# A change to a kernel

A Trainium2 kernel in raw Bass. Each change is traced through the code before it is run; then its result is given, and at the end why.

## The inputs

From the reference program:

~~~python
D_MODEL = 1024
BATCH = 1
SEQ = 512
DEPTH = 1
CHUNK = 64
Q_BLOCK = 128
MEM_TOKENS = 256
D_MIX = D_MODEL
RWKV_HEAD = 64
RWKV_WIDTH = D_MIX // 2
RWKV_HEADS = RWKV_WIDTH // RWKV_HEAD
DECAY_LORA = 64
AAA_LORA = 64
GATE_LORA = 128
RWKV_COLS = 3 * RWKV_WIDTH + DECAY_LORA + AAA_LORA + GATE_LORA
GN_EPS = 64e-5
DIFF_WIDTH = D_MIX - RWKV_WIDTH
DIFF_HEADS = 4
DIFF_VDIM = DIFF_WIDTH // DIFF_HEADS
DIFF_QKDIM = DIFF_VDIM // 2
DIFF_COLS = 3 * DIFF_WIDTH
D_IN_TOTAL = RWKV_COLS + DIFF_COLS
MEM_HEADS = 4
MEM_HEAD_DIM = D_MODEL // MEM_HEADS
D_FF = 4 * D_MODEL
RMS_EPS = 1e-5
NEG_INF = -1e30
DEPTH_2 = 2
HEAD_DIM = 128
EPS = 1e-6
N_HEADS_A = 4
A_WIDTH = N_HEADS_A * HEAD_DIM
IDX_HEADS = 8
IDX_DIM = 64
IDX_TOPK_MAX = 256
N_HEADS_B = 4
GLA_DK = 64
GLA_DV = 128
GLA_GATE_RANK = 16
GLA_TAU = 16.0
B_WIDTH = N_HEADS_B * GLA_DV
N_HEADS_C = 8
C_WIDTH = N_HEADS_C * HEAD_DIM
SB_QBLOCK = 128
ROPE_THETA = 500000.0
ROPE_FRACTION = 4
D_FF_2 = 4 * D_MODEL
def setup_inputs(seed=0):
    out = dict(first_inputs(seed))
    for name, value in second_inputs(seed + 1).items():
        if name != "x":
            out[name + "_2"] = value
    return out
def setup_inputs(seed=0):
    import zlib
    import numpy as np
    out = dict(_drawn_inputs(seed))
    spreads = {}
    factors = {'a0': 2.705,
     'k_k': 2.719,
     'lnx_b': 4.222,
     'norm_mem_w': 6.081,
     'norm_src_w': 4.614,
     'gq_a_2': 8.0,
     'gk_a_2': 8.0,
     'g_gla_2': 6.909,
     'gq_c_2': 8.0,
     'gk_c_2': 8.0}
    for name, (base, spread) in spreads.items():
        noise = np.random.default_rng([zlib.crc32(name.encode()), seed]).standard_normal(out[name].shape)
        drawn = base * np.exp(spread * noise) if base else spread * noise
        out[name] = __import__('jax').numpy.asarray(drawn.astype(out[name].dtype))
    for name, factor in factors.items():
        out[name] = (out[name] * factor).astype(out[name].dtype)
    return out
~~~

## The kernel

This version passes the check below. Parts that the changes do not touch are left out, as marked.

~~~python
from contextlib import ExitStack
import math
import numpy as np
import concourse.bass as bass
from concourse import mybir
F32 = mybir.dt.float32
F32R = mybir.dt.float32r
ACT = mybir.ActivationFunctionType
ALU = mybir.AluOpType
AX = mybir.AxisListType
P = 128
S = 512
KT = 8
# ... lines 14 to 19 left out
STREAM = [("rwkv_lora", 2), ("rwkv_k", 4), ("rwkv_r", 4), ("rwkv_v", 4),
# ... lines 21 to 26 left out
          ("c_in", 24), ("out_c", 8),
          ("up2a", 16), ("down2a", 16), ("up2b", 16), ("down2b", 16)]
UNIT = {}
UNITS = 0
for _name, _n in STREAM:
# ... lines 32 to 42 stand in the diff
    CO[_name] = (N_CONST, _n)
    N_CONST += _n
VECS = [("norm_mix", 8), ("norm_mem", 8), ("norm_src", 8), ("norm_mlp", 8), ("norm_final", 8),
# ... lines 46 to 57 left out
def constants():
# ... lines 59 to 64 left out
    put("ident", np.eye(P))
    put("ones", np.ones((P, P)))
    put("bd_ones", (row // 64 == col // 64) * 1.0)
# ... lines 68 to 107 left out
        self.sems, self.own, self.n, self.latest = sems, own, {}, None
    def inc(self, name=None):
        name = name or self.own
        self.n[name] = self.n.get(name, 0) + 1
        self.latest = (self.sems[name], self.n[name])
        return self.sems[name], 1
def build(nc, x_d, mem_d, w_d, c_d, v_d, out_d, stop=None):
    ctx = ExitStack()
    with ctx:
        def sb(name, shape):
            return ctx.enter_context(nc.sbuf_tensor(name, shape, F32))
# ... lines 119 to 124 left out
        H = sb("H", [P, KT, S])
        HN, (HNR,) = sb_both("HN", [P, KT, S])
        W = sb("W", [P, RING, KT * P])
        WH = ctx.enter_context(nc.sbuf_tensor("WH", [P, 2, KT * P], F32R))
        WL = ctx.enter_context(nc.sbuf_tensor("WL", [P, 2, KT * P], F32R))
        NA = 61
        AR, AR_PARTS = sb_both("AR", [P, NA, S])
        C = sb("C", [P, N_CONST])
# ... lines 133 to 139 stand in the diff
                 "sc_mm", "sc_max", "sc_exp", "prob", "tr_mm", "tr_ev", "pv_mm", "o_ev",
                 "on_sq", "on_mm", "on_rs", "on_out",
                 "ch_in", "ch_tr", "ch_trev", "ch_aq", "ch_aqev", "ch_t0", "ch_t0ev", "lv_x", "lv_xev", "lv_y", "lv_yev",
                 "w1_mm", "w1_ev", "kv_mm", "g_ev", "sa_mm", "sa_ev", "gu_mm", "y_mm", "y_ev",
                 "gn_in", "gn_mm", "gn_c", "gn_sq", "gn_rs", "mix_out",
                 "relu", "mlp_a",
                 "rope_mm", "rope_ev", "iw_tr", "iw_ev", "gate_mm", "gate_in", "gate_ln", "gb_ready", "idx_mm", "idx_r", "idx_acc",
                 "a_sq", "a_mm", "a_rs", "a_sc", "lv_d", "lv_e", "lv_in", "lvl_mm", "lvl_ev", "att",
# ... lines 148 to 153 stand in the diff
            return C[:, o + a:o + (n if b is None else b)]
        def vec(name, a=0, b=None):
            o, n = VO[name]
# ... lines 157 to 159 left out
        flat = AR[:, :, :].rearrange("p a n -> p (a n)")
# ... lines 161 to 163 left out
        SIG, CS, AG, KK, BON, GT = (AR[:, a:a + 4, :] for a in (15, 19, 23, 27, 31, 35))
        TMP = AR[:, 39:41, :]
        DQ, DK, DV = (AR[:, a:a + 4, :] for a in (41, 45, 49))
        SQ, ACC, LN, RS = AR[:, 48:56, :], AR[:, 56, :], AR[:, 57, :], AR[:, 58, :]
        PR1, PR2, PT, OSQ, OLN = AR[:, 53:55, :], AR[:, 55:57, :], AR[:, 57:59, :], AR[:, 59, :], AR[:, 60, :]
        def arr(a, b):
            return AR_PARTS[a // PART][:, a % PART:a % PART + b - a, :]
        MAH, MAL, RL = arr(0, 16), arr(16, 32), AR[:, 59:61, :]
        STEPS = {"diff": [(h, t) for h in range(4) for t in range(TT)],
                 "mem": [(h, t) for h in range(4) for t in range(TT)],
                 "A": [(h, t) for t in range(TT) for h in range(4)],
                 "C": [(h, t) for h in range(8) for t in range(TT)]}
        MAPS = {"diff": 2, "mem": 1, "A": 1, "C": 0}
# ... lines 177 to 194 left out
        def pk(a, n=1, w=None):
            return AR[:, a:a + n, :].rearrange("p a (h n) -> p (a h) n", n=w)
        AQ, BQ = pk(41, 4, 256), pk(45, 4, 256)
        TI, UI, XI = pk(49, 2, 128), pk(51, 2, 128), pk(53, 2, 128)
# ... lines 199 to 203 left out
        mview = AR[:, 0:8, :].rearrange("p a (b m) -> p (a b) m", m=MEM)
        MT, MN = mview[:, 0:8, :], mview[:, 8:16, :]
        MK = AR[:, 8:12, :].rearrange("p a (b m) -> p (a b) m", m=MEM)
# ... lines 207 to 213 stand in the diff
                  "oab": range(18, 26), "mlp1": range(40, 48), "c": range(48, 56), "oc": range(8, 16),
                  "mlp2": range(40, 48)}
        SPLIT_NO = {name: n for n, name in enumerate(SPLITS)}
        def x_full(x, k):
            return MN[:, k, :] if x == "src" else MO[:, k, :] if x == "mo" else CQ[:, k, :] if x == "oc" else HN[:, k, :]
# ... lines 219 to 225 stand in the diff
        GQ, GK, GV, OG = AR[:, 18:20, :], AR[:, 20:22, :], AR[:, 22:26, :], AR[:, 26:30, :]
        SCORE, RLU, T1 = AR[:, 30:34, :], AR[:, 35:37, :], AR[:, 37, :]
        WORK, EQ = AR[:, 35, :], AR[:, 36, :]
        SQA, RA, GB = AR[:, 38:40, :], AR[:, 40:42, :], AR[:, 42:44, :]
        GE = [AR[:, 44:46, :], AR[:, 46:48, :]]
        GQE, GKE, ATT = AR[:, 48:50, :], AR[:, 50:52, :], AR[:, 52:56, :]
        GEB, GED = AR[:, 0:2, :], AR[:, 2:4, :]
        GKT = AR[:, 38:40, :].rearrange("p a (t n) -> p (a t) n", n=256)
        GSH = AR[:, 40:42, :].rearrange("p a (t n) -> p (a t) n", n=256)
        GSQ = AR[:, 44:48, :]
        APR, APT = AR[:, 35:37, :], AR[:, 38:40, :]
# ... lines 237 to 240 left out
        VT = {"diff": 0, "mem": 4, "ab": 12, "c": 20}
# ... lines 242 to 248 left out
        CQ, CK, CV = AR[:, 0:8, :], AR[:, 8:16, :], AR[:, 16:24, :]
        CL, CN, CPR = (AR[:, a:a + 4, :] for a in (24, 28, 32))
        CR, CSQ, CRS = (AR[:, a:a + 2, :] for a in (36, 38, 40))
        CPT = AR[:, 42:46, :]
        C_ROUNDS = range(-4, 19)
        def PT_of(name):
            return {"diff": PT, "mem": MPT, "A": APT}[name]
# ... lines 256 to 264 stand in the diff
                    sp.dma_start(W[:, j, :], w_d[bass.ds(i * RING + j, 1), :, :].rearrange("a p n -> p (a n)"))\
                        .then_inc(slot_loaded[j], 16)
            for k in range(KT):
                sp.wait_ge(sems["norm_h"], RES[None] + k + 1)
                sp.dma_start(out_d[:, k, :], H[:, k, :]).then_inc(sems["stored"], 16)
            sp.wait_ge(sems["stored"], 16 * KT)
        @block.gpsimd
        def _(pool):
            def split_unit(i, j):
                pool.wait_ge(slot_loaded[j % RING], 16 * (BODY // RING * i + (j // RING + 1)))
                if not isinstance(i, int) or j >= 2:
                    pool.wait_ge(sems["w_used"], BODY * i + (j - 1))
                w = W[:, j % RING, :]
                pool.tensor_tensor(WH[:, j % 2, :], w, ones, ALU.mult).then_inc(sems["w_round"], 1)
                pool.wait_ge(sems["w_round"], BODY * i + (j + 1))
                pool.tensor_tensor(WL[:, j % 2, :], w, WH[:, j % 2, :].bitcast(F32), ALU.subtract)\
                    .then_inc(sems["w_split"], 1)
            ones = cst("ones", 0, 1).to_broadcast([P, KT * P])
            pool.wait_ge(sems["c_in"], 16)
# ... lines 284 to 289 left out
        def _(act):
            A = Count(sems, "act_step")
            ends = [0]
            def end_stage():
                ends[0] += 1
                act.drain().then_inc(sems["stage"], 1)
                act.wait_ge(sems["stage"], 3 * ends[0])
            def f(out, in_, func, **k):
                return act.activation(out, in_, func, **k)
            def rstd(n, eps, w=S):
                act.wait_ge(sems["norm_ms"], n + 1)
                f(LN[:, 0:w], PB[4][:, 0:w], ACT.Ln, scale=1.0 / 1024, bias=sc(eps)).then_inc(*A.inc())
                act.wait_ge(*A.latest)
                f(RS[:, 0:w], LN[:, 0:w], ACT.Exp, scale=-0.5).then_inc(*A.inc("norm_rs"))
            def round_x(x, norm=None):
                for k in range(KT):
                    if norm is not None:
                        act.wait_ge(sems["norm_out"], norm * KT + k + 1)
                    f(x_hi(x, k), x_full(x, k), ACT.Copy).then_inc(*A.inc("x_hi"))
# ... lines 309 to 320 stand in the diff
            f(LAME, PB[7][:, 0:2], ACT.Exp).then_inc(*A.inc("lam_exp"))
            round_x("mix", N_MIX)
            for m in range(14):
                used("rwkv_lora", m)
                f(PX[:, m, 1:PW], PB[m % 4][:, :], ACT.Copy).then_inc(*A.inc("ev_act"))
# ... lines 326 to 335 left out
            for p in range(4):
                act.wait_ge(sems["prep_mm"], 8 + p + 1)
                f(GT[:, p, :], PB[4 + p][:, :], ACT.Copy).then_inc(*A.inc("prep_act"))
            for m in range(4):
                used("diff_q", m)
                f(DQ[:, m, :], PB[(14 + m) % 4][:, :], ACT.Copy, scale=0.125).then_inc(*A.inc("ev_act"))
# ... lines 342 to 345 left out
            for p in range(4):
                f(CS[:, p, :], CS[:, p, :], ACT.Exp, scale=-0.5, bias=sc("kkb")).then_inc(*A.inc("kk_rs"))
            for m in range(4):
                used("diff_k", m)
                f(DK[:, m, :], PB[(18 + m) % 4][:, :], ACT.Copy).then_inc(*A.inc("ev_act"))
            for p in range(4):
                act.wait_ge(sems["cs_ready"], p + 1)
                f(SIG[:, p, :], SIG[:, p, :], ACT.Exp, scale=-DEC).then_inc(*A.inc("exp_ready"))
                if p >= 2:
                    act.wait_ge(sems["exp_used"], p - 1)
                f(TMP[:, p % 2, :], CS[:, p, :], ACT.Exp, scale=DEC).then_inc(*A.inc("exp_ready"))
                f(CS[:, p, :], CS[:, p, :], ACT.Exp, scale=-DEC).then_inc(*A.inc("exp_ready"))
            for m in range(5):
                if m < 4:
                    used("diff_v", m)
                    f(DV[:, m, :], PB[(22 + m) % 4][:, :], ACT.Copy).then_inc(*A.inc("vt_ev"))
                if m:
                    act.wait_ge(sems["vt_tr"], VT["diff"] + m)
                    f(DV[:, m - 1, :], PB[4 + (m - 1) % 2][:, :], ACT.Copy).then_inc(*A.inc("ev_act"))
            def tr_evac(name, j, n, bank=0):
# ... lines 366 to 369 left out
                f(PT_of(name)[:, j % 2, 0:n * P], PB[bank][:, 0:n * P], ACT.Copy).then_inc(*A.inc("tr_ev"))
            steps = STEPS["diff"]
            for i in range(len(steps) + PIPE + 2):
# ... lines 373 to 391 left out
                if 0 <= j < len(steps) and steps[j][1] == TT - 1:
# ... lines 393 to 396 left out
                    f(OLN, PB[1][:, :], ACT.Ln, scale=1.0 / P, bias=sc("eps1")).then_inc(*A.inc())
                    act.wait_ge(*A.latest)
                    f(OLN, OLN, ACT.Exp, scale=-0.5).then_inc(*A.inc("on_rs"))
            end_stage()
            for t in range(TT):
                for n, dst in enumerate((TOKA, TOKV, TOKB, TOKK)):
                    act.wait_ge(sems["ch_tr"], 4 * t + n + 1)
                    f(dst, PB[4 + n][:, :].rearrange("p (a n) -> p a n", n=P), ACT.Copy).then_inc(*A.inc("ch_trev"))
                act.wait_ge(sems["w1_mm"], 3 * t + 1)
                f(P1, PB[4][:, :].rearrange("p (a n) -> p a n", n=P), ACT.Copy).then_inc(*A.inc("w1_ev"))
                act.wait_ge(sems["w1_mm"], 3 * t + 2)
                f(TA, PB[5][:, :].rearrange("p (a n) -> p a n", n=P), ACT.Copy).then_inc(*A.inc("w1_ev"))
                act.wait_ge(sems["w1_mm"], 3 * t + 3)
                f(W1, PB[6][:, :].rearrange("p (a n) -> p a n", n=P), ACT.Copy, scale=-1.0).then_inc(*A.inc("w1_ev"))
                act.wait_ge(sems["y_mm"], t + 1)
                f(HN[:, 0:4, tile(t)], PB[7][:, :].rearrange("p (a n) -> p a n", n=P), ACT.Copy).then_inc(*A.inc("y_ev"))
# ... lines 413 to 417 left out
            for p in range(4):
                act.wait_ge(sems["gn_mm"], 4 + p + 1)
                f(SIG[:, p, :], PB[4 + p][:, :], ACT.Ln, scale=1.0 / 64, bias=sc("gn")).then_inc(*A.inc())
            act.wait_ge(*A.latest)
            for p in range(4):
                f(SIG[:, p, :], SIG[:, p, :], ACT.Exp, scale=-0.5).then_inc(*A.inc("gn_rs"))
            end_stage()
            act.dma_start(MT, mem_d).then_inc(sems["mem_in"], 16)
            round_x("out")
            act.preload_act_table_set("natural_log")
            act.wait_ge(sems["mem_in"], 16)
# ... lines 429 to 433 left out
            for k in range(KT):
                act.wait_ge(sems["norm_h"], RES[N_MEM] + k + 1)
                f(SQ[:, k, :], H[:, k, :], ACT.Square).then_inc(*A.inc("norm_sq"))
            rstd(N_MEM, "eps1")
            round_x("mem", N_MEM)
            for m in range(8):
                used("mem_k", m)
                f(MK[:, m, :], PB[m % 4][:, 0:MEM], ACT.Copy).then_inc(*A.inc("ev_act"))
            for m in range(9):
                if m < 8:
                    used("mem_v", m)
                    f(MV[:, :, tile(m)], PB[m % 4][:, 0:MEM].rearrange("p (t n) -> p t n", t=2), ACT.Copy).then_inc(*A.inc("vt_ev"))
                if m:
# ... lines 447 to 455 stand in the diff
                if i < len(steps):
                    act.wait_ge(sems["sc_max"], b + i + 1)
# ... lines 458 to 461 left out
                if 2 <= i < len(steps) + 2:
                    tr_evac("mem", i - 2, 2)
                if i >= PIPE:
                    h, t = steps[i - PIPE]
# ... lines 466 to 471 stand in the diff
            for k in range(KT):
                act.wait_ge(sems["norm_h"], RES[N_MLP] + k + 1)
                f(SQ[:, k, :], H[:, k, :], ACT.Square).then_inc(*A.inc("norm_sq"))
# ... lines 475 to 477 left out
            def mlp(n, nxt, eps):
                for half in range(2):
                    done = 32 * n + 16 * half
                    up = UNIT[f"up{n}{'ab'[half]}"]
                    def hidden_tile(i, j):
                        act.wait_ge(sems["w_used"], i * 4 + (up + j + 1))
# ... lines 484 to 487 left out
                        act.activation(RL[:, j % 2, :], RL[:, j % 2, :], ACT.Square).then_inc(sems["hid_sq"], 1)
                        act.wait_ge(sems["hid_sq"], i * 4 + (done + j + 1))
                        hi = MAH[:, i * 4 + j, :] if isinstance(i, int) else MAH[:, bass.ds(i * 4 + j, 1), :].rearrange("p a n -> p (a n)")
                        act.activation(hi, RL[:, j % 2, :], ACT.Copy).then_inc(sems["hid_hi"], 1)
# ... lines 492 to 499 left out
                for k in range(KT):
                    act.wait_ge(sems["norm_h"], RES[nxt] + k + 1)
                    f(SQ[:, k, :], H[:, k, :], ACT.Square).then_inc(*A.inc("norm_sq"))
# ... lines 503 to 507 left out
            for k in range(KT):
                act.wait_ge(sems["norm_out"], N_FINAL * KT + k + 1)
                f(SQ[:, k, :], H[:, k, :], ACT.Square).then_inc(*A.inc("norm_sq"))
# ... lines 511 to 513 left out
            def ev2(i, out, scale=1.0, func=ACT.Copy):
                act.wait_ge(sems["w_used"], UNIT["i_q"] + i + 1)
                f(out, PB[i % 2][:, :], func, scale=scale).then_inc(*A.inc("ev_act"))
            def head_rstd(j, bank, out, done, nm, nr):
# ... lines 518 to 520 left out
                f(out, PB[bank][:, :], ACT.Ln, scale=1.0 / P, bias=sc("eps2")).then_inc(*A.inc())
                act.wait_ge(*A.latest)
                f(out, out, ACT.Exp, scale=-0.5).then_inc(*A.inc(nr))
            for i in range(30):
# ... lines 525 to 529 left out
                if 19 <= i < 27:
                    last_v = VA[:, i - 19, :] if i < 23 else GV[:, i - 23, :]
                    act.wait_ge(sems["vt_tr"], VT["ab"] + i - 18)
                    f(last_v, PB[2][:, :], ACT.Copy).then_inc(*A.inc("ev_act"))
                if 18 <= i < 26:
                    act.wait_ge(sems["w_used"], UNIT["i_q"] + i + 1)
                    f(dst, PB[i % 2][:, :], ACT.Copy).then_inc(*A.inc("vt_ev"))
# ... lines 537 to 540 left out
                if i == 7:
# ... lines 542 to 545 left out
                    f(GE[1], GE[1], ACT.Exp, scale=-1.0).then_inc(*A.inc())
                    act.wait_ge(*A.latest)
                    f(GE[1], GE[1], ACT.Ln, bias=sc("one")).then_inc(*A.inc("gate_ln"))
                if 7 <= i < 11:
                    for n in range(6 * (i - 7), 6 * (i - 7) + 6):
# ... lines 551 to 554 left out
                        f(RLU[:, n % 2, 0:w], PB[6 + n % 2][:, 0:w], ACT.Relu, scale=0.125).then_inc(*A.inc("idx_r"))
                if 10 <= i < 18:
# ... lines 557 to 559 left out
                    act.wait_ge(sems["ev_act"], EV2 + i + 1)
# ... lines 561 to 629 left out
            for r in C_ROUNDS:
# ... lines 631 to 658 left out
                if r % 2 == 0 and 0 <= hd - 1 < 8:
                    act.wait_ge(sems["vt_tr"], VT["c"] + hd)
                    f(CV[:, hd - 1, :], PB[7][:, :], ACT.Copy).then_inc(*A.inc("ev_act"))
                if r % 2 == 0 and hd < 8:
                    for c, x in enumerate((CQ, CK)):
                        act.wait_ge(sems["w_used"], UNIT["c_in"] + 3 * hd + c + 1)
                        f(x[:, hd, :], PB[2 + c][:, :], ACT.Copy).then_inc(*A.inc("ev_act"))
# ... lines 666 to 669 left out
                if r % 2 and hd < 8:
                    c_rms(0, hd)
                    act.wait_ge(sems["w_used"], UNIT["c_in"] + 3 * hd + 3)
                    f(CV[:, hd, :], PB[2][:, :], ACT.Copy).then_inc(*A.inc("vt_ev"))
                    c_rms(1, hd)
                if r >= 3:
                    h, t = steps[2 * r - 6]
                    act.wait_ge(sems["pv_mm"], b + 2 * r - 4)
                    f(CQ[:, h, t * P:(t + 2) * P], PB[1][:, 0:2 * P], ACT.Copy).then_inc(*A.inc("o_ev"))
# ... lines 679 to 681 left out
            for k in range(KT):
                act.wait_ge(sems["norm_h"], RES[N_FFN1] + k + 1)
                f(SQ[:, k, :], H[:, k, :], ACT.Square).then_inc(*A.inc("norm_sq"))
# ... lines 685 to 689 left out
        def _(dve):
            D = Count(sems, "dve_step")
            ends = [0]
            def end_stage():
                ends[0] += 1
                dve.drain().then_inc(sems["stage"], 1)
                dve.wait_ge(sems["stage"], 3 * ends[0])
            def tt(out, a, b, op):
                return dve.tensor_tensor(out, a, b, op)
# ... lines 699 to 710 left out
            def rest(x, k):
                dve.wait_ge(sems["x_hi"], SPLIT_NO[x] * KT + k + 1)
                tt(x_lo(x, k), x_full(x, k), x_hi(x, k).bitcast(F32), ALU.subtract).then_inc(*D.inc("x_lo"))
# ... lines 714 to 721 left out
            def residual(n, unit, bank, per=1):
                for k in range(KT):
                    dve.wait_ge(sems["w_used"], UNIT[unit] + per * (k + 1))
                    tt(H[:, k, :], H[:, k, :], PB[bank(k)][:, :], ALU.add).then_inc(*D.inc("norm_h"))
# ... lines 726 to 730 left out
            def mlp(n):
                for half in range(2):
                    done = 32 * n + 16 * half
                    with dve.Fori(0, 4) as i:
                        for j in range(4):
                            dve.wait_ge(sems["hid_hi"], i * 4 + (done + j + 1))
                            lo, hi = (a[:, bass.ds(i * 4 + j, 1), :].rearrange("p a n -> p (a n)") for a in (MAL, MAH))
                            tt(lo, RL[:, j % 2, :], hi.bitcast(F32), ALU.subtract).then_inc(sems["mlp_a"], 1)
                    if half == 0:
                        for k in range(KT):
                            dve.wait_ge(sems["w_used"], UNIT[f"down{n}a"] + 2 * (k + 1))
                            tt(H[:, k, :], H[:, k, :], PB[6 + k % 2][:, :], ALU.add).then_inc(*D.inc("half_h"))
                dve.wait_ge(sems["half_h"], KT * (n + 1))
            dve.memset(PX[:, :, 0:1], 0.0).then_inc(*D.inc())
            dve.wait_ge(sems["v_in"], 16)
            dve.wait_ge(sems["c_in"], 16)
            tt(LAMP, vec("lam", 0, 2), vec("lam", 2, 4), ALU.mult).then_inc(*D.inc("lam_in"))
            ts(SUBW, vec("subln"), 0.8, None, ALU.mult).then_inc(*D.inc())
# ... lines 749 to 755 stand in the diff
            dve.wait_ge(*D.latest)
            ts(NLAM, NLAM, 0.2, None, ALU.subtract).then_inc(*D.inc())
            def shift(m, name=None):
                dve.wait_ge(sems["ev_act"], m + 1)
                cur = PX[:, m, 1:PW]
                tt(TMP[:, m % 2, :], PX[:, m, 0:S], cur, ALU.subtract).then_inc(*D.inc())
# ... lines 762 to 785 left out
                ts(CS[:, p, :], PB[4 + p][:, :], 1e-24, KK_SCALE, ALU.max, ALU.mult).then_inc(*D.inc("kkln_in"))
            for p in range(4):
                dve.wait_ge(sems["kk_rs"], p + 1)
# ... lines 789 to 794 stand in the diff
                tt(SIG[:, p, :], CS[:, p, :], SIG[:, p, :], ALU.subtract).then_inc(*D.inc("cs_ready"))
            for p in range(4):
# ... lines 797 to 807 left out
            for i in range(len(steps) + PIPE + 2):
                if i < len(steps):
                    w = (steps[i][1] + 1) * P
                    dve.wait_ge(sems["sc_mm"], i + 1)
                    banks = [PB[4 + 2 * (i % 2)], PB[5 + 2 * (i % 2)]]
                    for pb in banks:
                        tt(pb[:, w - 64:w], pb[:, w - 64:w], cst("chunk_bias"), ALU.add).then_inc(*D.inc())
                    dve.wait_ge(*D.latest)
                    for m, pb in enumerate(banks):
# ... lines 817 to 840 left out
            def four(bank):
                return PB[bank][:, :].rearrange("p (a n) -> p a n", n=P)
            def heads4(x, q):
                return x[:, q::2, :]
# ... lines 845 to 847 left out
            eye = cst("ident").unsqueeze(1).to_broadcast([P, 4, P])
            for t in range(TT):
# ... lines 850 to 858 left out
                for q in range(2):
                    dve.wait_ge(sems["ch_aq"], 10 * t + 8 + q + 1)
                    tt(heads4(TI, q), four(q), pairm, ALU.mult).then_inc(*D.inc("ch_aqev"))
                dve.wait_ge(*D.latest)
                for q in range(2):
                    tt(heads4(TI, q), eye, heads4(TI, q), ALU.subtract).then_inc(*D.inc("ch_t0ev"))
                for q in range(2):
                    tt(heads4(UI, q), AQ[:, q::2, 0:P], pairt, ALU.mult).then_inc(*D.inc())
                dve.wait_ge(*D.latest)
                for q in range(2):
                    tt(heads4(UI, q), eye, heads4(UI, q), ALU.subtract).then_inc(*D.inc("ch_t0ev"))
                for l in range(5):
                    m = cst("low_mask", (l + 1) * P, (l + 2) * P).unsqueeze(1).to_broadcast([P, 4, P])
                    for q in range(2):
# ... lines 873 to 881 stand in the diff
                    g, g1 = GS[c % 3], GS[(c + 1) % 3]
                    tt(TG, g, ECH[:, :, c:c + 1].to_broadcast([P, 4, P]), ALU.mult).then_inc(*D.inc())
                    dve.wait_ge(sems["sa_mm"], c + 1)
                    tt(SA[r], W1[r], four(0)[r], ALU.subtract).then_inc(*D.inc("sa_ev"))
                    dve.wait_ge(sems["gu_mm"], c + 1)
                    tt(g1[0:64, :, 0:64], TG[0:64, :, 0:64], four(1)[0:64, :, 0:64], ALU.add).then_inc(*D.inc())
                    tt(g1[64:128, :, 64:128], TG[64:128, :, 64:128], four(1)[64:128, :, 64:128], ALU.add)\
# ... lines 889 to 906 left out
            dve.wait_ge(sems["mem_in"], 16)
# ... lines 908 to 911 left out
            for i in range(len(steps) + 1):
                if i < len(steps):
                    dve.wait_ge(sems["sc_mm"], BASE["mem"] + i + 1)
                    rd(nmax(i), PB[4 + i % 2][:, 0:MEM], ALU.max, negate=True).then_inc(*D.inc("sc_max"))
                if i:
                    j = i - 1
                    dve.wait_ge(sems["sc_exp"], EXPB["mem"] + j + 1)
# ... lines 919 to 953 left out
            stt(GB, GE[0], 0.0, GE[1], ALU.min, ALU.subtract).then_inc(*D.inc())
# ... lines 955 to 959 left out
            def rel(l, dst):
                s = LEVELS[l]
                g = GB.rearrange("p a (g n) -> p (a g) n", n=2 * s)
                tt(dst.rearrange("p a (g n) -> p (a g) n", n=2 * s), g, g[:, :, s - 1:s].to_broadcast([P, 1024 // (2 * s), 2 * s]),
                   ALU.subtract).then_inc(*D.inc("lv_d"))
# ... lines 965 to 1006 left out
                dve.tensor_tensor_scan(WORK[:, 0:w], cst("ones", 0, 1).to_broadcast([P, w]), EQ[:, 0:w], 0.0, ALU.mult, ALU.add)\
# ... lines 1008 to 1116 left out
                dve.tensor_tensor_scan(rc[:, ::-1], cst("ones", 0, 1).to_broadcast([P, w]), la[:, ::-1], 0.0, ALU.mult, ALU.add)\
# ... lines 1118 to 1128 left out
            for k in range(KT):
                dve.wait_ge(sems["w_used"], UNIT["down2b"] + 2 * (k + 1))
                tt(H[:, k, :], H[:, k, :], PB[6 + k % 2][:, :], ALU.add).then_inc(*D.inc("norm_h"))
        @block.tensor
        def _(pe):
# ... lines 1134 to 1137 left out
            def end_stage():
                ends[0] += 1
                pe.drain().then_inc(sems["stage"], 1)
                pe.wait_ge(sems["stage"], 3 * ends[0])
# ... lines 1142 to 1151 left out
            def weights(u, j):
                pe.wait_ge(sems["w_split"], u + 1)
                return lambda k: (WH[:, j % 2, tile(k)], WL[:, j % 2, tile(k)])
            def first_pair(banks, x, u, width=S):
                for n, b in enumerate(banks):
                    take(b)
                    w = weights(u + n, u + n)
                    for k in range(KT):
                        if n == 0:
                            pe.wait_ge(sems["x_hi"], SPLIT_NO[x] * KT + k + 1)
# ... lines 1162 to 1164 left out
                for n, b in enumerate(banks):
                    for k in range(KT):
                        if n == 0:
                            pe.wait_ge(sems["x_lo"], SPLIT_NO[x] * KT + k + 1)
                        ins = pe.matmul(PB[b][:, 0:width], WH[:, (u + n) % 2, tile(k)], x_lo(x, k)[:, 0:width], start=False, stop=k == KT - 1)
                    ins.then_inc(sems["w_used"], 1)
# ... lines 1171 to 1180 left out
            def project(n, bank0, ev, x, first=True, width=S, banks=4, evbase=0):
                for m in range(n):
                    u = unit[0]
                    b = (bank0 + m) % banks
                    if first and m == 0:
                        first_pair((b, (b + 1) % banks), x, u, width)
                    elif not first or m > 1:
                        take(b)
                        product(PB[b][:, 0:width], weights(u, u), planes_of(x, 0, width)).then_inc(*T.inc("w_used"))
                    unit[0] += 1
                    free[b] = (ev, evbase + m + 1)
            def to_tokens(bank, src, n, ev, tiles=TT):
                pe.wait_ge(sems["vt_ev"], n + 1)
# ... lines 1194 to 1196 left out
                last.then_inc(*T.inc("vt_tr"))
                free[bank] = ("ev_act", ev)
            def norm_sum(n, width=S):
                pe.wait_ge(sems["norm_acc"], n + 1)
                mm(PB[4][:, 0:width], cst("ones"), ACC[:, 0:width]).then_inc(*T.inc("norm_ms"))
                free[4] = ("norm_rs", n + 1)
            pe.wait_ge(sems["c_in"], 16)
            pe.wait_ge(sems["lam_in"], 1)
            mm(PB[7][:, 0:2], cst("ones"), LAMP).then_inc(*T.inc("lam_mm"))
# ... lines 1206 to 1212 left out
            project(14, 0, "ev_act", "mix")
            pe.wait_ge(sems["sig_ready"], 1)
            for p in range(4):
                prep(p, vec("dec_aaa_up", p * P, (p + 1) * P)[0:64], PX[0:64, LORA, 1:PW])
            for p in range(4):
                prep(4 + p, vec("dec_aaa_up", p * P, (p + 1) * P)[64:128], PX[64:128, LORA, 1:PW])
# ... lines 1219 to 1224 stand in the diff
            project(4, 18, "ev_act", "mix", first=False, evbase=18)
            for p in range(4):
                pe.wait_ge(sems["bonus_in"], p + 1)
                prep(16 + p, cst("bd_ones"), BON[:, p, :])
            for m in range(5):
                if m < 4:
                    project(1, 22 + m, "vt_ev", "mix", first=False, evbase=VT["diff"] + m)
# ... lines 1232 to 1234 left out
            for i in range(len(steps) + PIPE + 1):
                j = i - PIPE - 1
                if 0 <= j < len(steps) and steps[j][1] == TT - 1:
# ... lines 1238 to 1240 left out
                    mm(PB[1][:, :], cst("ones"), OSQ).then_inc(*T.inc("on_mm"))
                    free[1] = ("on_rs", h + 1)
                if i < len(steps):
                    h, t = steps[i]
                    w = (t + 1) * P
                    if i == 0:
                        pe.wait_ge(sems["ev_act"], 26)
# ... lines 1248 to 1283 left out
            for t in range(TT):
# ... lines 1285 to 1310 left out
                for l in range(5):
                    for q in range(2):
# ... lines 1313 to 1319 stand in the diff
                            if e == 3:
# ... lines 1321 to 1327 stand in the diff
                                last.then_inc(*T.inc("lv_y"))
                        if l == 0 and q == 0:
                            pe.wait_ge(sems["ch_trev"], 4 * t + 4)
                        for e in range(4):
                            h = 2 * e + q
# ... lines 1333 to 1339 stand in the diff
                        last.then_inc(*T.inc("w1_mm"))
                for h in range(8):
# ... lines 1342 to 1377 left out
            for p in range(4):
                mm(PB[p][:, :], cst("bd_ones"), HN[:, p, :]).then_inc(*T.inc("gn_mm"))
            for p in range(4):
                pe.wait_ge(sems["gn_sq"], p + 1)
                mm(PB[4 + p][:, :], cst("bd_ones"), SIG[:, p, :]).then_inc(*T.inc("gn_mm"))
            end_stage()
            project(4, 0, "norm_h", "out", evbase=RES[N_MEM])
            norm_sum(N_SRC, MEM)
            project(4, 4, "norm_h", "out", first=False, evbase=RES[N_MEM] + 4)
            take(4)
            norm_sum(N_MEM)
            evb = 26
            project(8, 0, "ev_act", "src", width=MEM, evbase=evb)
            for m in range(9):
                if m < 8:
# ... lines 1393 to 1407 stand in the diff
                            last.then_inc(*T.inc("sc_mm"))
                    free[b] = ("sc_exp", EXPB["mem"] + i + 1)
# ... lines 1410 to 1419 left out
                if j >= 0:
# ... lines 1421 to 1424 left out
                    for d in range(2):
                        for k in range(2):
                            last = mm(PB[b][:, tile(d)], MV[:, k, h * MEM + d * P:h * MEM + (d + 1) * P], MPT[:, j % 2, tile(k)], start=k == 0, stop=k == 1)
# ... lines 1428 to 1433 stand in the diff
            take(4)
            end_stage()
            norm_sum(N_MLP)
            def mlp(n, nxt):
                x = f"mlp{n}"
                for half in range(2):
                    done = 32 * n + 16 * half
                    up, down = UNIT[f"up{n}{'ab'[half]}"], UNIT[f"down{n}{'ab'[half]}"]
                    def up_unit(i, j):
# ... lines 1443 to 1451 left out
                        product(PB[j][:, :], w, planes_of(x)).then_inc(sems["w_used"], 1)
# ... lines 1453 to 1457 left out
                    def down_unit(i, m, g):
                        w = weights(i * 4 + (down + 2 * m + g), g)
                        if g == 0 and not isinstance(i, int):
                            if half == 0:
                                pe.wait_ge(sems["half_h"], i * 2 + (KT * n + m - 1))
                            else:
                                pe.wait_ge(sems["norm_h"], i * 2 + (RES[nxt] + m - 1))
                        elif g == 0 and half:
                            pe.wait_ge(sems["half_h"], KT * n + KT - 1 + m)
                        if isinstance(i, int) and m == 0:
                            pe.wait_ge(sems["mlp_a"], done + 8 * (g + 1))
                        product(PB[6 + m][:, :], w, lambda k: (MAH[:, g * KT + k, :], MAL[:, g * KT + k, :]), g == 0, g == 1)\
                            .then_inc(sems["w_used"], 1)
# ... lines 1471 to 1485 left out
            def rope_mm(j):
                if j < 5:
                    pe.wait_ge(sems["ev_act"], EV2 + j + 1)
# ... lines 1489 to 1491 left out
                mm(PB[3][:, :], cst("rope_i" if j < 5 else "rope_a"), rope_plane(j)).then_inc(*T.inc("rope_mm"))
                free[3] = ("rope_ev", j + 1)
            for i in range(30):
# ... lines 1495 to 1500 left out
                if i == 7:
                    pe.wait_ge(sems["ev_act"], EV2 + 6)
# ... lines 1503 to 1521 left out
                if 11 <= i < 19:
# ... lines 1523 to 1525 left out
                    mm(PB[2][:, :], cst("ones"), SQA[:, j % 2, :]).then_inc(*T.inc("a_mm"))
# ... lines 1527 to 1558 left out
                    pe.wait_ge(sems["ev_act"], EV2 + 26)
# ... lines 1560 to 1661 left out
                        pe.wait_ge(sems["ev_act"], EV3 + 3 * h + 3)
# ... lines 1663 to 1766 left out
~~~

## The check

Each version is built for the chip and then run in the instruction-level simulator with its race detector on. The run must end, and the outputs must be finite and agree with the reference within bounds. A version can fail by a data race, a semaphore race, a deadlock, NaN or inf, wrong values, a read of memory that it has not written, or a refusal by the build. The simulator fills memory that was never written with NaN and refuses most reads of bytes that still belong to an earlier tile.

## Change 1, to the kernel above

~~~diff
--- before.py
+++ after.py
@@ -32,11 +32,12 @@
     UNIT[_name] = UNITS
     UNITS += _n
 STREAM_UNITS = -(-UNITS // BODY) * BODY
-CONSTS = [("ident", 128), ("ones", 128), ("bd_ones", 128), ("rope_a", 128), ("rope_i", 128),
+CONSTS = [("ones", 128), ("scalars", 8), ("ident", 128), ("bd_ones", 128), ("rope_a", 128), ("rope_i", 128),
           ("cos_a", 512), ("sin_a", 512), ("cos_i", 512), ("sin_i", 512),
           ("reset64", 512), ("reset128", 512),
           ("bd_strict", 128), ("bd_incl", 128), ("low_mask", 6 * 128), ("gla_mask", 8 * 128),
-          ("chunk_bias", 64), ("strict", 128), ("strict_bias", 128), ("scalars", 8)]
+          ("chunk_bias", 64), ("strict", 128), ("strict_bias", 128)]
+FIRST_CONSTS = 136
 CO = {}
 N_CONST = 0
 for _name, _n in CONSTS:
@@ -133,7 +134,7 @@
         V = sb("V", [P, N_VEC])
         SM = sb("SM", [P, 192])
         PB = [ctx.enter_context(nc.psum_tensor(f"PB{i}", [P, S], F32)) for i in range(8)]
-        names = ["w_used", "w_round", "w_split", "x_hi", "x_lo", "vt_ev", "vt_tr", "hid_sq", "hid_hi", "half_h", "act_step", "dve_step", "pool_step", "stage", "x_in", "mem_in", "c_in", "v_in", "stored",
+        names = ["w_used", "w_round", "w_split", "x_hi", "x_lo", "vt_ev", "vt_tr", "hid_sq", "hid_hi", "half_h", "act_step", "dve_step", "pool_step", "stage", "mem_in", "c_in", "c_rest", "v_in", "stored",
                  "norm_h", "norm_sq", "norm_acc", "norm_ms", "norm_rs", "norm_out",
                  "ev_act", "ev_dve", "lora_in", "kk_sq", "bonus_in", "prep_mm", "prep_act", "prep_dve",
                  "sig_ready", "a_ready", "kkln_in", "kk_rs", "cs_ready", "exp_ready", "exp_used", "lam_in", "lam_mm", "lam_exp",
@@ -148,6 +149,7 @@
                  "g_eb", "g_ed", "gla_out", "g_ede", "ke_in", "ke_tr", "ke_ev", "kv2_mm", "sh_ev", "go_mm", "go_sq", "go_nm", "go_ln", "go_rs", "go_ev",
                  "c_sq", "c_nm", "c_rs", "c_sc", "c_rln", "c_abs", "c_exp", "c_l", "c_nl", "c_la", "c_prob"]
         sems = {n: ctx.enter_context(nc.semaphore(n)) for n in names}
+        x_in = [ctx.enter_context(nc.semaphore(f"x_in{i}")) for i in range(KT // 2)]
         slot_loaded = [ctx.enter_context(nc.semaphore(f"slot_loaded{i}")) for i in range(RING)]
         def cst(name, a=0, b=None):
             o, n = CO[name]
@@ -207,7 +209,7 @@
         MV = AR[:, 12:16, :].rearrange("p (t a) n -> p t (a n)", t=2)
         MNH = arr(36, 40).rearrange("p a (b m) -> p (a b) m", m=MEM)
         MNL = arr(4, 8).rearrange("p a (b m) -> p (a b) m", m=MEM)
-        MQ, MO = AR[:, 16:24, :], AR[:, 24:32, :]
+        MQ, MO = AR[:, 16:24, :], AR[:, 40:48, :]
         MPR, MPT = AR[:, 32:34, :], AR[:, 34:36, :]
         SPLITS = {"mix": [53, 54, 55, 56, 57, 59, 60, 58], "out": range(24, 32), "src": None, "mem": range(24, 32),
                   "mo": range(16, 24), "mlp0": range(40, 48), "ab": [5, 30, 34, 56, 57, 59, 60, 58],
@@ -219,7 +221,7 @@
         def x_hi(x, k):
             return MNH[:, k, :] if x == "src" else arr(SPLITS[x][k], SPLITS[x][k] + 1)[:, 0, :]
         def x_lo(x, k):
-            plane = 24 + k if x == "mo" else k if x == "oc" else None
+            plane = 40 + k if x == "mo" else k if x == "oc" else None
             return MNL[:, k, :] if x == "src" else HNR[:, k, :] if plane is None else arr(plane, plane + 1)[:, 0, :]
         IQ, IK, MISC = AR[:, 0:4, :], AR[:, 4, :], AR[:, 47, :]
         QA, KA, VA = AR[:, 6:10, :], AR[:, 10:14, :], AR[:, 14:18, :]
@@ -256,9 +258,12 @@
         block = ctx.enter_context(nc.Block())
         @block.sync
         def _(sp):
-            sp.dma_start(C[:, :], c_d).then_inc(sems["c_in"], 16)
+            sp.dma_start(C[:, 0:FIRST_CONSTS], c_d[:, 0:FIRST_CONSTS]).then_inc(sems["c_in"], 16)
+            for k in range(0, KT, 2):
+                sp.dma_start(H[:, k:k + 2, :], x_d[:, k:k + 2, :]).then_inc(x_in[k // 2], 16)
             for j in range(RING):
                 sp.dma_start(W[:, j, :], w_d[j, :, :]).then_inc(slot_loaded[j], 16)
+            sp.dma_start(C[:, FIRST_CONSTS:], c_d[:, FIRST_CONSTS:]).then_inc(sems["c_rest"], 16)
             with sp.Fori(1, STREAM_UNITS // RING) as i:
                 for j in range(RING):
                     sp.wait_ge(sems["w_split"], i * RING + (j - RING + 1))
@@ -309,12 +314,12 @@
             def used(name, i):
                 act.wait_ge(sems["w_used"], UNIT[name] + i + 1)
             act.preload_act_table_set("natural_log")
-            act.dma_start(H[:, :, :], x_d).then_inc(sems["x_in"], 16)
             act.dma_start(V[:, :], v_d).then_inc(sems["v_in"], 16)
             act.wait_ge(sems["c_in"], 16)
             act.wait_ge(sems["v_in"], 16)
-            act.wait_ge(sems["x_in"], 16)
             for k in range(KT):
+                if k % 2 == 0:
+                    act.wait_ge(x_in[k // 2], 16)
                 f(SQ[:, k, :], H[:, k, :], ACT.Square).then_inc(*A.inc("norm_sq"))
             rstd(N_MIX, "eps1")
             act.wait_ge(sems["lam_mm"], 1)
@@ -447,9 +452,11 @@
                     act.wait_ge(sems["vt_tr"], VT["mem"] + m)
                     f(MV[:, :, tile(m - 1)], PB[5 + (m - 1) % 2][:, 0:MEM].rearrange("p (t n) -> p t n", t=2), ACT.Copy)\
                         .then_inc(*A.inc("ev_act"))
-            for m in range(8):
+            def mem_query(m):
                 used("mem_q", m)
-                f(MQ[:, m, :], PB[m % 4][:, :], ACT.Copy, scale=1.0 / 16).then_inc(*A.inc("ev_act"))
+                f(MQ[:, m, :], PB[6 + m % 2][:, :], ACT.Copy, scale=1.0 / 16).then_inc(*A.inc("ev_act"))
+            mem_query(0)
+            mem_query(1)
             steps = STEPS["mem"]
             b = BASE["mem"]
             for i in range(len(steps) + PIPE):
@@ -466,6 +473,8 @@
                     act.wait_ge(sems["pv_mm"], b + i - PIPE + 1)
                     f(MO[:, 2 * h:2 * h + 2, tile(t)], PB[2 + (i - PIPE) % 2][:, 0:MEM].rearrange("p (j n) -> p j n", j=2), ACT.Copy)\
                         .then_inc(*A.inc("o_ev"))
+                if i % 2 and i < 12:
+                    mem_query(2 + i // 2)
             act.wait_ge(*A.latest)
             round_x("mo")
             act.preload_act_table_set("natural_log")
@@ -749,7 +758,8 @@
             ts(KA1, vec("k_a"), -1.0, 1.0, ALU.mult, ALU.add).then_inc(*D.inc())
             for k in range(KT):
                 add_squares(N_MIX, k)
-            dve.wait_ge(sems["x_in"], 16)
+            for n in range(KT // 2):
+                dve.wait_ge(x_in[n], 16)
             scale_out(N_MIX, lambda k: H[:, k, :], "norm_mix", x="mix")
             dve.wait_ge(sems["lam_exp"], 1)
             tt(NLAM, LAME[:, 1:2], LAME[:, 0:1], ALU.subtract).then_inc(*D.inc())
@@ -789,6 +799,7 @@
                 tt(KK[:, p, :], KK[:, p, :], CS[:, p, :], ALU.mult).then_inc(*D.inc())
                 dve.wait_ge(*D.latest)
                 tt(AG[:, p, :], AG[:, p, :], KK[:, p, :], ALU.mult).then_inc(*D.inc())
+            dve.wait_ge(sems["c_rest"], 16)
             for p in range(4):
                 dve.tensor_tensor_scan(CS[:, p, :], cst("reset64"), SIG[:, p, :], 0.0, ALU.mult, ALU.add).then_inc(*D.inc())
                 dve.wait_ge(*D.latest)
@@ -873,9 +884,10 @@
                         dve.wait_ge(sems["lv_x"], 10 * t + 2 * l + q + 1)
                         tt(heads4(XI, q), four(q), m, ALU.mult).then_inc(*D.inc("lv_xev"))
                     for q in range(2):
-                        dve.wait_ge(sems["lv_y"], 20 * t + 4 * l + 2 * q + 1)
-                        tt(heads4(TI, q), heads4(TI, q), four(2 + q), ALU.subtract).then_inc(*D.inc("lv_yev"))
-                        dve.wait_ge(sems["lv_y"], 20 * t + 4 * l + 2 * q + 2)
+                        if l < 4:
+                            dve.wait_ge(sems["lv_y"], 18 * t + 4 * l + 2 * q + 1)
+                            tt(heads4(TI, q), heads4(TI, q), four(2 + q), ALU.subtract).then_inc(*D.inc("lv_yev"))
+                        dve.wait_ge(sems["lv_y"], 18 * t + (4 * l + 2 * q + 2 if l < 4 else 17 + q))
                         tt(heads4(UI, q), heads4(UI, q), four(4 + q), ALU.subtract).then_inc(*D.inc("lv_yev"))
                 for c in (2 * t, 2 * t + 1):
                     r = slice(64 * (c % 2), 64 * (c % 2) + 64)
@@ -1219,6 +1231,7 @@
             for p in range(4):
                 prep(8 + p, vec("g_up", p * P, (p + 1) * P), PX[:, GD, 1:PW])
             project(4, 14, "ev_act", "mix", first=False, evbase=14)
+            pe.wait_ge(sems["c_rest"], 16)
             for p in range(4):
                 pe.wait_ge(sems["kk_sq"], p + 1)
                 prep(12 + p, cst("bd_ones"), CS[:, p, :])
@@ -1313,7 +1326,7 @@
                         if l == 0:
                             pe.wait_ge(sems["ch_t0ev"], 4 * t + 4)
                         else:
-                            pe.wait_ge(sems["lv_yev"], 20 * t + 4 * (l - 1) + 2 * q + 2)
+                            pe.wait_ge(sems["lv_yev"], 18 * t + 4 * (l - 1) + 2 * q + 2)
                         for e in range(4):
                             h = 2 * e + q
                             last = mm(bank4(q, e), AQ[:, h, 0:P], TI[:, h, :])
@@ -1321,7 +1334,7 @@
                                 last.then_inc(*T.inc("lv_x"))
                     for q in range(2):
                         pe.wait_ge(sems["lv_xev"], 10 * t + 2 * l + q + 1)
-                        for e in range(4):
+                        for e in range(4 if l < 4 else 0):
                             h = 2 * e + q
                             last = mm(bank4(2 + q, e), UI[:, h, :], XI[:, h, :])
                             if e == 3:
@@ -1333,7 +1346,7 @@
                             last = mm(bank4(4 + q, e), XI[:, h, :], UI[:, h, :])
                             if e == 3:
                                 last.then_inc(*T.inc("lv_y"))
-                pe.wait_ge(sems["lv_yev"], 20 * t + 20)
+                pe.wait_ge(sems["lv_yev"], 18 * t + 18)
                 for h in range(8):
                     last = mm(PB[4][:, h * 64:h * 64 + 64], BQ[:, h, 0:P], TOKV[:, h // 2, 64 * (h % 2):64 * (h % 2) + 64])
                     if h == 7:
@@ -1393,15 +1406,15 @@
                     project(1, m, "vt_ev", "src", first=False, width=MEM, evbase=VT["mem"] + m)
                 if m:
                     to_tokens(5 + (m - 1) % 2, lambda t: MV[:, t, tile(m - 1)], VT["mem"] + m - 1, evb + 8 + m, 2)
-            project(8, 0, "ev_act", "mem", evbase=evb + 16)
+            project(2, 6, "ev_act", "mem", evbase=evb + 16, banks=8)
             steps = STEPS["mem"]
             b0 = BASE["mem"]
-            pe.wait_ge(sems["ev_act"], evb + 24)
             for i in range(len(steps) + PIPE):
                 if i < len(steps):
                     h, t = steps[i]
                     b = 4 + i % 2
                     take(b)
+                    pe.wait_ge(sems["ev_act"], evb + 16 + 2 * h + 2)
                     for j in range(2):
                         last = mm(PB[b][:, 0:MEM], MQ[:, 2 * h + j, tile(t)], MK[:, 2 * h + j, :], start=j == 0, stop=j == 1)
                         if j:
@@ -1428,6 +1441,8 @@
                             if d and k:
                                 last.then_inc(*T.inc("pv_mm"))
                     free[b] = ("o_ev", j + 1)
+                if i % 2 == 0 and i < 12:
+                    project(1, 6 + i // 2 % 2, "ev_act", "mem", first=False, evbase=evb + 18 + i // 2, banks=8)
             pe.wait_ge(sems["o_ev"], 16)
             take(0)
             project(8, 0, "norm_h", "mo", evbase=RES[N_MLP])
~~~

### Trace

1. The hunks, in order.
   - CONSTS is reordered: `ones` at 0, `scalars` at 128, `ident` from 136. `FIRST_CONSTS = 136`.
   - `x_in` leaves `names`, `c_rest` joins it, and a list `x_in` of four semaphores is made.
   - `MO` moves from planes 24:32 to 40:48. `x_lo` for "mo" moves to `40 + k`.
   - SP loads C in two parts and H in four pairs.
   - ACT waits `x_in[k // 2]` per pair. DVE waits on all four.
   - `mem_query` reads PB[6 + m % 2]. Two calls precede the attention loop and six run inside it. PE projects the same way.
   - DVE and PE gain a wait on `c_rest`.
   - Level 4 of the inverse loses the TI update, so `lv_y` and `lv_yev` go from 20 to 18 per tile.

2. Constants. 128 + 8 = 136, so C[:, 0:136] holds exactly `ones` and `scalars`. Does anything read past column 136 before `c_rest`? Pool's printed read is `cst("ones", 0, 1)`. ACT's printed reads go through `sc(...)`. PE's early reads are `cst("ones")` for LAMP and for norm sums. `prep(0..11)` takes its weights from `vec(...)`, which is V. The first printed `cst("bd_ones")` is in prep(12), after `pe.wait_ge(sems["c_rest"], 16)`. Transposes with `ident` and the rope matrices come later on PE. DVE's first printed read is `cst("reset64")`, directly after its wait; `chunk_bias` and the masks follow. Omitted DVE lines 762-785 and PE lines 1206-1212 cannot be checked. The two DMAs write disjoint columns with separate semaphores, so each 16 means its own data landed, as the Trainium skill's DMA page requires.

3. H. Four DMAs cover planes 0-1, 2-3, 4-5 and 6-7, each with its own semaphore. ACT waits at k = 0, 2, 4, 6 before squaring. DVE's `scale_out` reads H only after all four waits. No printed line still names `sems["x_in"]`. Net growth is four semaphores; the printed name lists plus the rings come to somewhere under 200, against the 256 on the core, of which some are reserved.

4. Level counts. For l = 0..3, PE increments `lv_y` per q for PB[2+q] and then PB[4+q]: values 18t + 4l + 2q + 1 and + 2. After l = 3 the count is 18t + 16. At l = 4, `range(0)` issues nothing, and its increment sits inside the loop, so there is none. PB[4] then gives 17 and PB[5] gives 18. DVE waits 17 + q, a match. `lv_yev` is 16 after l = 3 and 18 after l = 4. PE at l = 4 waits 18t + 12 + 2q + 2, which is 14 or 16: TI and UI of that q are done. Its final wait is 18t + 18. For t = 3 that is 72 = 4 × 18.

5. Does the dropped TI update lose a value? TI's printed use is as the right operand in `mm(bank4(q, e), AQ[:, h, 0:P], TI[:, h, :])`, which feeds the next level, and level 4 has none. The last PB[4+q] product reads XI and UI, not the updated TI. A left operand enters transposed, so applying the inverse to token matrices calls for UI, its transpose. The W1 lines are left out, so a use of TI there cannot be excluded, but the printed algebra does not ask for one.

6. Are the banks and XI still protected? PB[2+q] is next written after tile t. DVE's read at l = 3 precedes `lv_yev` 18t + 16, already awaited by PE. DVE rewrites XI only after a later `lv_x`. The Trainium skill's TensorE page states that matmuls complete in program order, so the older XI reads are finished by then.

7. First mem_q pair. `project(2, 6, ..., banks=8)` gives b = 6, so first_pair runs on (6, 7), with units 0 and 1. free[6] = evb+17 and free[7] = evb+18. Bank 6 was last used by `to_tokens` at m = 8 (5 + 7 % 2 = 6), freed at ev_act evb+16. `take(6)` uses that, and ACT reaches it without needing mem_q. Bank 7 was last touched in the gn stage, before `end_stage`. ACT reads PB[6] and PB[7] for m = 0, 1.

8. Loop units. `6 + i // 2 % 2` gives i = 0: bank 6, event evb+19; i = 2: bank 7, evb+20; i = 10: bank 7, evb+24. ACT at i = 1 takes m = 2 from PB[6]; i = 3, m = 3 from PB[7]; i = 11, m = 7 from PB[7]. Six units, m = 2..7, the same order. Unit numbers keep rising by one, so weight buffers and `w_split` match.

9. Deadlock? Score step i = 0 waits evb+18, given before the loop. Step 4 (h = 1) waits evb+20: ACT's m = 3 at iteration 3, whose projection PE issued at iteration 2. Step 8 waits evb+22: ACT 7, PE 6. Step 12 waits evb+24: ACT 11, PE 10. For bank reuse, PE at i = 4 takes bank 6 at evb+19, which is ACT iteration 1. Pool splits a unit once the one two back is used, and that is always behind PE. The exact transpose offsets are in omitted lines, but each ACT dependency lies in an earlier iteration than the PE wait.

10. Bank sharing in the loop: scores 4/5, transposes read from bank 0, PV 2/3, projections 6/7. All disjoint. The removed wait on evb+24 also guarded MK and MV; evb+18 exceeds evb+16, so it still covers both. The old `vt_ev` reads of banks 0-3 were awaited inside `to_tokens`.

11. Planes during overlap. Late mem_q products read hi planes 24:32 and lo planes in HNR. The old MO at 24:32 would have overwritten them; the new MO at 40:48 does not. MPR and MPT hold 32:36, MQ 16:24, MNH 36:40, SQ 48:56. DQ and AQ's former contents in 41:48 are behind `end_stage`. No printed line writes HN in the loop.

12. The moved MO. `round_x("mo")` writes 16:24 after the last o_ev, and so after every score read of MQ. ACT's latest increment is that o_ev, because mem_query stops at i = 11. DVE's `rest` writes the lo part in place over 40 + k after ACT's hi copy of k. Does mlp0's hi part, also 40:48, overwrite lo planes still being read? `round_x` for it follows `norm_out`, which follows the norm over all eight `norm_h`, each after a "mo" product's `w_used`. All those reads are complete.

13. Weighing. The riskiest new access is mlp0's hi write over planes 40:48, closed by the norm_h to norm_out chain; next is the interleaved MQ use, closed by `evb + 16 + 2 * h + 2`. Omitted readers of C, TI or the old 20-per-tile counts leave some doubt. The printed lines show no fault, and a pass is forecast.

Verdict before the run: it passes the check (chance of passing: 88 in 100).

### Result

The version passed the check.

## Why change 1 passed

A near version failed with a semaphore race:

~~~text
SemaphoreRace: SP (I-66) increments semaphore 115:c_in from 16 to 32 and is not ordered after Pool (I-132)'s wait for it >= 16, which can be met by SP (I-57) (incremented it to 16) and also by this update: on hardware the wait may pass after either.
~~~

From that version to this one:

~~~diff
--- before.py
+++ after.py
@@ -135,5 +135,5 @@
         SM = sb("SM", [P, 192])
         PB = [ctx.enter_context(nc.psum_tensor(f"PB{i}", [P, S], F32)) for i in range(8)]
-        names = ["w_used", "w_round", "w_split", "x_hi", "x_lo", "vt_ev", "vt_tr", "hid_sq", "hid_hi", "half_h", "act_step", "dve_step", "pool_step", "stage", "mem_in", "c_in", "v_in", "stored",
+        names = ["w_used", "w_round", "w_split", "x_hi", "x_lo", "vt_ev", "vt_tr", "hid_sq", "hid_hi", "half_h", "act_step", "dve_step", "pool_step", "stage", "mem_in", "c_in", "c_rest", "v_in", "stored",
                  "norm_h", "norm_sq", "norm_acc", "norm_ms", "norm_rs", "norm_out",
                  "ev_act", "ev_dve", "lora_in", "kk_sq", "bonus_in", "prep_mm", "prep_act", "prep_dve",
@@ -264,5 +264,5 @@
             for j in range(RING):
                 sp.dma_start(W[:, j, :], w_d[j, :, :]).then_inc(slot_loaded[j], 16)
-            sp.dma_start(C[:, FIRST_CONSTS:], c_d[:, FIRST_CONSTS:]).then_inc(sems["c_in"], 16)
+            sp.dma_start(C[:, FIRST_CONSTS:], c_d[:, FIRST_CONSTS:]).then_inc(sems["c_rest"], 16)
             with sp.Fori(1, STREAM_UNITS // RING) as i:
                 for j in range(RING):
@@ -800,5 +800,5 @@
                 dve.wait_ge(*D.latest)
                 tt(AG[:, p, :], AG[:, p, :], KK[:, p, :], ALU.mult).then_inc(*D.inc())
-            dve.wait_ge(sems["c_in"], 32)
+            dve.wait_ge(sems["c_rest"], 16)
             for p in range(4):
                 dve.tensor_tensor_scan(CS[:, p, :], cst("reset64"), SIG[:, p, :], 0.0, ALU.mult, ALU.add).then_inc(*D.inc())
@@ -1232,5 +1232,5 @@
                 prep(8 + p, vec("g_up", p * P, (p + 1) * P), PX[:, GD, 1:PW])
             project(4, 14, "ev_act", "mix", first=False, evbase=14)
-            pe.wait_ge(sems["c_in"], 32)
+            pe.wait_ge(sems["c_rest"], 16)
             for p in range(4):
                 pe.wait_ge(sems["kk_sq"], p + 1)
~~~

The place where this could most easily have broken is the split load of C. SP now issues two DMAs into C. The first carries columns 0:136 and signals `c_in`. The rest comes after the H and W loads and signals `sems["c_rest"]`. Pool, ACT and PE take their early constants after a wait for `c_in` at 16, and DVE waits for it too.

In the near version the second DMA also incremented `c_in`, and DVE and PE waited for 32. The message names that update: SP (I-66) takes `c_in` from 16 to 32 and is not ordered after Pool (I-132)'s wait for 16, which SP (I-57) can also meet. Pool's line is `pool.wait_ge(sems["c_in"], 16)`. Nothing makes SP issue the second load after Pool has passed that wait, or after the first load's increments have arrived.

The Trainium skill's DMA page gives the hardware reason: each participating engine adds its own 1, so two DMAs in flight on one semaphore can reach 16 before the first has landed.

Here the line `sp.dma_start(C[:, FIRST_CONSTS:], c_d[:, FIRST_CONSTS:]).then_inc(sems["c_rest"], 16)` leaves `c_in` with one 16-step update. `dve.wait_ge(sems["c_rest"], 16)` precedes `cst("reset64")`, and `pe.wait_ge(sems["c_rest"], 16)` precedes `cst("bd_ones")`. The rule comes from the message, with that page behind it.

The trace in hindsight. The forecast was right. Step 2 decided it: "separate semaphores, so each 16 means its own data landed" is what the near version lacks. Step 3 applies the same reasoning to the four H loads.

Step 11 is right on "SQ 48:56" but gives too wide a range in "DQ and AQ's former contents in 41:48": `DQ` is `AR[:, a:a + 4, :]` at 41, so planes 41:45, and `AQ` is `pk(41, 4, 256)`, also 41:45. Planes 45:49 are DK and BQ. The conclusion about `end_stage` is unaffected.

Steps 2, 5 and 9 left omitted reads of C, uses of TI in the W1 products and transpose offsets open. The pass settles these for the simulator's check; no run on a chip is shown.

To carry over. When one load is split into several DMAs in flight, check that an early wait cannot be met by a later part's increments, and that every engine waits on the semaphore of the part it reads or on a later signal of an engine that did.
